# A change to a kernel

A Trainium2 kernel in raw Bass. Each change is traced through the code before it is run; then its result is given, and at the end why.

## The inputs

From the reference program:

~~~python
D_MODEL = 1024
BATCH = 1
SEQ = 512
DEPTH = 2
CHUNK = 64
MEM_LEN = 256
N_MIXERS = 4
GROUP_W = D_MODEL // N_MIXERS
POOL_GROUPS = 4
POOL_CH = GROUP_W // POOL_GROUPS
POOL_WINDOWS = (2, 4, 8, 16)
SCONV_W = 3
DIFF_HEADS = 4
DIFF_DV = GROUP_W // DIFF_HEADS
DIFF_DK = DIFF_DV // 2
ROT_DIMS = DIFF_DK // 4
ROPE_THETA = 500000.0
CONF_W = 31
X_HEADS = 4
X_HD = D_MODEL // X_HEADS
D_FF = ((8 * D_MODEL // 3 + 127) // 128) * 128
Q_BLOCK = 128
EPS = 1e-6
POOL_COLS = GROUP_W
SCONV_COLS = 3 * GROUP_W
DIFF_COLS = 3 * GROUP_W
CONF_COLS = 2 * GROUP_W
IN_COLS = POOL_COLS + SCONV_COLS + DIFF_COLS + CONF_COLS
SPLITS = [POOL_COLS, POOL_COLS + SCONV_COLS, POOL_COLS + SCONV_COLS + DIFF_COLS]
kernel_name = "hybrid_parallel_group_streaming_encoder"
_drawn_inputs = setup_inputs
def setup_inputs(seed: int = 0) -> dict:
    key = jax.random.key(seed)
    ks = iter(jax.random.split(key, 64))
    def nrm(shape, scale):
        return scale * jax.random.normal(next(ks), shape, jnp.float32)
    def gain(shape):
        return 1.0 + nrm(shape, 0.02)
    L, D, F, G = DEPTH, D_MODEL, D_FF, GROUP_W
    return {
        "x": nrm((BATCH, SEQ, D), 1.0),
        "mem": nrm((BATCH, MEM_LEN, D), 1.0),
        "positions": jnp.broadcast_to(jnp.arange(SEQ, dtype=jnp.int32), (BATCH, SEQ)),
        "f1_pre_g": gain((L, D)),
        "f1_w_gate": nrm((L, D, F), D ** -0.5),
        "f1_w_up": nrm((L, D, F), D ** -0.5),
        "f1_w_down": nrm((L, F, D), F ** -0.5),
        "f1_post_g": gain((L, D)),
        "mix_pre_g": gain((L, D)),
        "w_in": nrm((L, D, IN_COLS), D ** -0.5),
        "pool_w": nrm((L, POOL_GROUPS, POOL_CH, POOL_CH), POOL_CH ** -0.5),
        "pool_scale": gain((L, G)),
        "sconv_w": nrm((L, SCONV_W, G), SCONV_W ** -0.5),
        "lam_q1": nrm((L, DIFF_DK), 0.1),
        "lam_k1": nrm((L, DIFF_DK), 0.1),
        "lam_q2": nrm((L, DIFF_DK), 0.1),
        "lam_k2": nrm((L, DIFF_DK), 0.1),
        "diff_subln_g": gain((L, DIFF_DV)),
        "conf_dw_w": nrm((L, CONF_W, G), CONF_W ** -0.5),
        "conf_dw_b": nrm((L, G), 0.02),
        "conf_ln_g": gain((L, G)),
        "conf_ln_b": nrm((L, G), 0.02),
        "w_o": nrm((L, D, D), D ** -0.5),
        "mix_post_g": gain((L, D)),
        "x_pre_g": gain((L, D)),
        "x_mem_g": gain((L, D)),
        "x_wq": nrm((L, D, D), D ** -0.5),
        "x_wk": nrm((L, D, D), D ** -0.5),
        "x_wv": nrm((L, D, D), D ** -0.5),
        "x_wo": nrm((L, D, D), D ** -0.5),
        "x_post_g": gain((L, D)),
        "f2_pre_g": gain((L, D)),
        "f2_w_gate": nrm((L, D, F), D ** -0.5),
        "f2_w_up": nrm((L, D, F), D ** -0.5),
        "f2_w_down": nrm((L, F, D), F ** -0.5),
        "f2_post_g": gain((L, D)),
    }
def setup_inputs(seed=0):
    import zlib
    import numpy as np
    out = dict(_drawn_inputs(seed))
    spreads = {}
    factors = {'f1_pre_g': 2.69,
     'f1_post_g': 3.856,
     'pool_scale': 5.801,
     'lam_q2': 3.022,
     'diff_subln_g': 6.017,
     'conf_dw_b': 3.923,
     'conf_ln_g': 7.132,
     'conf_ln_b': 8.0,
     'mix_post_g': 3.094,
     'x_pre_g': 3.68,
     'x_post_g': 3.664,
     'f2_pre_g': 5.297,
     'f2_post_g': 22.463}
    for name, (base, spread) in spreads.items():
        noise = np.random.default_rng([zlib.crc32(name.encode()), seed]).standard_normal(out[name].shape)
        drawn = base * np.exp(spread * noise) if base else spread * noise
        out[name] = __import__('jax').numpy.asarray(drawn.astype(out[name].dtype))
    for name, factor in factors.items():
        out[name] = (out[name] * factor).astype(out[name].dtype)
    return out
~~~

## The kernel

This version passes the check below. Parts that the changes do not touch are left out, as marked.

~~~python
import math
from contextlib import ExitStack
import numpy as np
import concourse.bass as bass
from concourse import mybir
F32, F32R, I32 = mybir.dt.float32, mybir.dt.float32r, mybir.dt.int32
ALU, ACT, AX = mybir.AluOpType, mybir.ActivationFunctionType, mybir.AxisListType
P, D, SEQ, DEPTH, MEM, FF = 128, 1024, 512, 2, 256, 2816
KD, KF, KFH = D // P, FF // P, FF // P // 2
EPS = 1e-6
POOL_WINDOWS = (2, 4, 8, 16)
SCW, CFW = 3, 31
DIFF_DK, DIFF_DV, DIFF_H, X_H, X_HD, CHUNK = 32, 64, 4, 4, 256, 64
ROT, THETA = DIFF_DK // 4, 500000.0
# ... lines 15 to 17 left out
BASE, NB = {}, 0
for _n, _k in SIZES:
    BASE[_n] = NB
    NB += _k
DT, NDT = {}, 0
for _n, _k in (("f1gu", 2 * KF), ("f1dn", KD), ("win", 18), ("wo", KD), ("qx", KD), ("xo", KD),
               ("f2gu", 2 * KF), ("f2dn", KD)):
    DT[_n] = NDT
# ... lines 26 to 31 stand in the diff
               ("f2_post_g", KD), ("pool_scale", 2), ("sconv_w", 2 * SCW), ("subln", 1),
               ("conf_w", 2 * CFW), ("conf_b", 2), ("ln_g", 2), ("ln_b", 2)):
    PAR[_n] = NPAR
    NPAR += _k
C_ID, C_FREQ, C_SIGN, C_INVW, C_EDGE, C_ROW = 0, 128, 129, 130, 132, 164
NCONST = C_ROW + 128 + CHUNK
(S_PRE1, S_MEM, S_POST1, S_PRE2, S_LN, S_POST2, S_PRE3, S_POST3, S_PRE4, S_POST4), NSTAT = range(10), 10
H_PRE1, H_PRE2, H_MIX, H_PRE3, H_OX, H_PRE4, NH = 0, 8, 16, 22, 30, 38, 46
# ... lines 40 to 46 stand in the diff
    ctx = ExitStack()
    with ctx:
        place = [(nc.sbuf_base + 63) // 64 * 64]
        def at(name, shape, dt, where=None):
            n = int(np.prod(shape[1:])) * 4
            off = place[0] if where is None else where
            t = nc.alloc_sbuf_tensor_at(name, shape, dt, offset=off)
            if where is None:
                place[0] += (n + 31) // 32 * 32
            return t
# ... lines 57 to 62 left out
        w_hi = at("w_hi", [P, RING, KFH, P], F32R)
        w_lo = at("w_lo", [P, RING, KFH, P], F32R)
        mem_hi = at("mem_hi", [P, KD, MEM], F32R)
        mem_lo = at("mem_lo", [P, KD, MEM], F32R)
        const = at("const", [P, NCONST], F32)
        ones = at("ones", [P, P], F32)
# ... lines 69 to 75 stand in the diff
        r_mem = at("r_mem", [P, MEM], F32)
        r_pre = at("r_pre", [P, SEQ], F32)
# ... lines 78 to 84 stand in the diff
        att_s = at("att_s", [P, 2, 3, 4], F32)
        ident = const[:, C_ID:C_ID + P]
        r_at = place[0]
        hid_hi = at("hid_hi", [P, KF, SEQ], F32R)
        hid_lo = at("hid_lo", [P, KF, SEQ], F32R)
# ... lines 90 to 100 left out
        kx = r_alloc("kx", [P, KD, MEM])
# ... lines 102 to 104 left out
        vx = at("vx", [P, MEM // P, D], F32, vx_at)
# ... lines 106 to 119 left out
        upad = r_alloc("upad", [P, 2, CFW - 1 + SEQ])
# ... lines 121 to 124 left out
        sqx = at("sqx", [P, KD, SEQ], F32, p_at)
# ... lines 126 to 132 left out
        y_r = at("y_r", [P, KD, SEQ], F32, cross_at)
        px = r_alloc("px", [P, 2, X_H, MEM])
        pxt = r_alloc("pxt", [P, 2, X_H, SEQ])
        assert rp[0] <= place[0]
# ... lines 137 to 144 stand in the diff
            return ctx.enter_context(nc.semaphore(name))
        w_loaded = [sem("w_loaded0"), sem("w_loaded1")]
# ... lines 147 to 153 stand in the diff
        silu_done, prod_done = sem("silu_done"), sem("prod_done")
        hid_hi_done, hid_lo_done = sem("hid_hi_done"), sem("hid_lo_done")
        consts_in, x_in, poolw_in = sem("consts_in"), sem("x_in"), sem("poolw_in")
        mem_in, pos_in, mem_n, mem_hi_done, mem_lo_done = sem("mem_in"), sem("pos_in"), sem("mem_n"), sem("mem_hi_done"), sem("mem_lo_done")
# ... lines 158 to 164 stand in the diff
        v_tr, v_tok, vx_tr, vx_tok = sem("v_tr"), sem("v_tok"), sem("vx_tr"), sem("vx_tok")
        a_s, a_max, a_exp, a_mix, a_tr, a_trc, a_pv = (sem(n) for n in ("a_s", "a_max", "a_exp", "a_mix", "a_tr", "a_trc", "a_pv"))
        o_sq, o_out, o_tr, yc_hi, yc_lo = (sem(n) for n in ("o_sq", "o_out", "o_tr", "yc_hi", "yc_lo"))
        x_s, x_max, x_exp, x_nrm, x_tr, x_trc, x_pv = (sem(n) for n in ("x_s", "x_max", "x_exp", "x_nrm", "x_tr", "x_trc", "x_pv"))
        stored = sem("stored")
        def g(name, i=0):
            return par[:, PAR[name] + i:PAR[name] + i + 1]
# ... lines 172 to 179 stand in the diff
            with sp.Fori(0, DEPTH) as l:
                def load(p, s, kc, src):
                    sp.wait_ge(w_lo_done, 2 * p + s + 1)
                    sp.dma_start(w_in_f32[:, s, 0:kc, :], src.rearrange("p (k m) -> p k m", k=kc))\
                        .then_inc(w_loaded[s], 16)
                def loads(lo, n, kc, dram, first):
                    with sp.Fori(0, n // 2) as j:
                        for s in range(2):
                            load(l * (NB // 2) + lo // 2 + j, s, kc,
                                 dram[bass.ds(l * (NB - 4 * KD if kc == KD else 4 * KD) + first + 2 * j + s, 1), :, :]
                                 .rearrange("a p n -> (a p) n"))
                loads(BASE["f1gu"], 2 * KF, KD, w8_d, 0)
                for s in range(2):
                    load(l * (NB // 2) + BASE["f1dn"] // 2, s, KFH,
                         wd_d[bass.ds(l * 4 * KD + s, 1), :, :].rearrange("a p n -> (a p) n"))
# ... lines 195 to 228 stand in the diff
                            pe.wait_ge(act_tiles, l * NAT + (KD if name == "vx" else 0) + 2 * j + s + 1)
                        else:
# ... lines 231 to 238 stand in the diff
                            product(s, width, (l * (NB // 2) + BASE[name] // 2 + j, s), (0, KD), rhs, True, True, chunk)
                    peel = after != (None, None)
                    if peel:
                        for sem_, value in inputs:
                            pe.wait_ge(sem_, value)
                        for s in range(2):
                            tile(0, s, chunk if s == 0 else None)
                            if after[s]:
                                after[s]()
                    with pe.Fori(1 if peel else 0, n_tiles // 2) as j:
                        if not peel:
                            for sem_, value in inputs:
                                pe.wait_ge(sem_, value)
                        for s in range(2):
                            tile(j, s)
                def h_rhs(k):
                    return h_hi[:, k, :], h_lo[:, k, :]
                def hid_rhs(k):
                    return hid_hi[:, k, :], hid_lo[:, k, :]
                def mem_rhs(k):
                    return mem_hi[:, k, :], mem_lo[:, k, :]
                def sums(no, n, width, tiles, bank=B_STAT):
                    for m in range(n):
                        for c in range(width // P):
                            mm = pe.matmul(ps[:, bank, c:c + 1], tiles(m)[:, c * P:(c + 1) * P], ones[:, 0:1],
                                           start=(m == 0 and c == 0), stop=(m == n - 1), skip_group_check=True)
                    mm.then_inc(stat_sum, 1)
                def spread(no, width=SEQ, bank=B_BC):
                    pe.wait_ge(stat_diag, l * NSTAT + no + 1)
                    pe.matmul(ps[:, bank, 0:width], ones[:, :], diag[:, 0:width // P, :], start=True, stop=True)\
# ... lines 269 to 274 stand in the diff
                    pe.wait_ge(ysq_ready, (l * 4 + nth) * KD + KD + RING)
                    pe.wait_ge(ysq_used, (l * 4 + nth) * NY + NY + RING)
                    sums(no, 2, SEQ, lambda m: (acc[:, :], epi[:, 1, :])[m])
                def mem_sums():
                    pe.wait_ge(sq_ready, l * 6 + 2)
# ... lines 280 to 290 stand in the diff
                    for c in range(QB):
                        mm = pe.transpose(ps[:, 4 + t, c * P:(c + 1) * P], vt[:, t, c * P:(c + 1) * P], ident)
                    mm.then_inc(v_tr, 1)
                pe.wait_ge(u_ready, l + 1)
                pe.wait_ge(dve_tiles, l * NDT + DT["win"] + 18 + RING)
                for t in range(2):
                    mm = pe.matmul(ps[:, 0, :], mean256[:, :], u[:, t, :], start=(t == 0), stop=(t == 1))
                mm.then_inc(mu_done, 1)
                def scores(n):
                    qb, h = n // DIFF_H, n % DIFF_H
                    keys = (qb + 1) * P
                    if n == 0:
                        pe.wait_ge(r_ready, l * NSTAT + S_PRE2 + 1)
                        pe.wait_ge(v_tok, l * 2 + 2)
                        pe.wait_ge(qk_ready, l * 4 + 4)
                    if n >= 2:
                        pe.wait_ge(a_exp, l * NUNIT + n - 1)
                    for c in range(2):
                        f = (2 * h + c) * DIFF_DK
                        t, r = f // P, f % P
                        bank = 2 + 2 * (n % 2) + c
                        pe.matmul(ps[:, bank, 0:keys], qk[r:r + DIFF_DK, t, qb * P:(qb + 1) * P],
                                  qk[r:r + DIFF_DK, 2 + t, 0:keys], start=True, stop=False)
                        mm = pe.matmul(ps[:, bank, keys - CHUNK:keys], const[r:r + 1, C_ROW:C_ROW + P],
                                       const[r:r + 1, C_ROW + P:C_ROW + P + CHUNK], start=False, stop=True)
                    mm.then_inc(a_s, 1)
                def mix_transpose(n):
# ... lines 318 to 320 left out
                    for k in range(n // DIFF_H + 1):
                        mm = pe.transpose(ps[:, 6, k * P:(k + 1) * P], amix[:, n % 2, k * P:(k + 1) * P], ident)
                    mm.then_inc(a_tr, 1)
                def values(n):
# ... lines 325 to 330 left out
                    for k in range(qb + 1):
                        mm = pe.matmul(ps[:, (7, 1)[qb % 2], h * DIFF_DV:(h + 1) * DIFF_DV],
                                       amix_t[:, n % 2, k * P:(k + 1) * P], v[:, k, h * DIFF_DV:(h + 1) * DIFF_DV],
                                       start=(k == 0), stop=(k == qb))
                    mm.then_inc(a_pv, 1)
                def out_transpose(qb):
# ... lines 337 to 339 left out
                    for t in range(2):
                        mm = pe.transpose(ps[:, 0, t * P:(t + 1) * P], oc[:, t * P:(t + 1) * P], ident)
                    mm.then_inc(o_tr, 1)
                for t in range(NUNIT + 5):
                    if t < NUNIT:
                        scores(t)
                    if 2 <= t <= NUNIT + 1:
                        mix_transpose(t - 2)
# ... lines 348 to 353 stand in the diff
                        sums(S_LN, 2, SEQ, lambda m: epi[:, m, :], bank=0)
                    if t == 6:
                        spread(S_LN, bank=1)
                    if t == NUNIT + 1:
                        pe.wait_ge(mixed, l * 2 + 2)
                        pe.wait_ge(poolw_in, l * 16 + 16)
                        pe.wait_ge(a_exp, l * NUNIT + NUNIT - 1)
                        for i in range(2):
# ... lines 362 to 370 stand in the diff
                    if n >= 2:
                        pe.wait_ge(vx_tok, l * 4 + n - 1)
                    for f in range(4):
                        mm = pe.transpose(ps[:, 2 + n % 2, f * P:(f + 1) * P],
                                          vxt[:, 4 * (n % 2) + f, (n // 2) * P:(n // 2 + 1) * P], ident)
                    mm.then_inc(vx_tr, 1)
                pe.wait_ge(dve_tiles, l * NDT + DT["qx"] + KD + RING)
                pe.wait_ge(vx_tok, l * 4 + 4)
                pe.wait_ge(r_ready, l * NSTAT + S_PRE3 + 1)
                for t in range(QB + 2):
                    if t < QB:
                        if t >= 2:
                            pe.wait_ge(x_exp, l * QB + t - 1)
                        for h in range(X_H):
                            for c in range(2):
                                mm = pe.matmul(ps[:, 2 + 2 * (t % 2) + h // 2, (h % 2) * MEM:(h % 2 + 1) * MEM],
                                               qx[:, 2 * h + c, t * P:(t + 1) * P], kx[:, 2 * h + c, :],
                                               start=(c == 0), stop=(c == 1))
                        mm.then_inc(x_s, 1)
                    if t >= 2:
# ... lines 391 to 393 left out
                        for mc in range(2):
                            for h in range(X_H):
                                mm = pe.transpose(ps[:, 6 + mc, h * P:(h + 1) * P],
                                                  px[:, t % 2, h, mc * P:(mc + 1) * P], ident)
                        mm.then_inc(x_tr, 1)
                pe.wait_ge(x_trc, l * QB + QB)
                for n in range(2 * X_H):
                    if n >= 2:
                        pe.wait_ge(h_lo_done, l * NH + H_OX + n - 1)
                    for mc in range(2):
                        mm = pe.matmul(ps[:, n % 2, :], vx[:, mc, n * P:(n + 1) * P], pxt[:, mc, n // 2, :],
# ... lines 405 to 419 stand in the diff
            with act.Fori(0, DEPTH) as l:
                LB = l * (NB // 2)
                def prep(p, s, kc):
                    act.wait_ge(w_loaded[s], (LB + p + 1) * 16)
# ... lines 424 to 438 stand in the diff
                def y_square(name, m, s):
                    act.wait_ge(dve_tiles, l * NDT + DT[name] + m + 1 + RING)
                    act.wait_ge(ysq_used, (l * 4 + POST[name][1]) * NY + m - 1 + RING)
                    act.activation(epi[:, s, :], ps[:, s, :], ACT.Square).then_inc(ysq_ready, 1)
                def ffn(n, no):
                    base = BASE[f"f{n}gu"] // 2
                    fi = l * 2 * KF + (n - 1) * KF
                    def pair(j, kc, first=False):
# ... lines 447 to 451 left out
                        act.wait_ge(dve_tiles, l * NDT + DT[f"f{n}gu"] + 2 * j + 1 + RING)
# ... lines 453 to 479 left out
                def out_project(name):
                    with act.Fori(0, KD // 2) as j:
                        for s in range(2):
                            prep(BASE[name] // 2 + j + 1, s, KD)
                            y_square(name, 2 * j + s, s)
                def memory_project(name, dst, post, no, gain):
                    hi_after = {2: (0,), 3: (1,), 4: (2, 3), 5: (4,), 6: (5, 6), 7: (7,)}
                    for m in range(KD):
                        prep(BASE[name] // 2 + m // 2 + 1, m % 2, KD)
                        act.activation(dst[:, m, :], ps[:, m % 2, 0:MEM], ACT.Copy).then_inc(act_tiles, 1)
                        if m == 1:
                            take_r(post, r_post)
                        for c in hi_after.get(m, ()):
                            x_hi(no, gain, c)
                    x_squares()
                act.wait_ge(par_ready, l + 1)
                prep(0, 0, KD)
# ... lines 497 to 503 stand in the diff
                def sines(t):
                    act.wait_ge(trig_arg, l + 1)
# ... lines 506 to 512 left out
                for j in range(9):
# ... lines 514 to 517 left out
                    if j == 2:
                        act.wait_ge(dve_tiles, l * NDT + DT["win"] + 4 + RING)
# ... lines 520 to 607 left out
                for n in range(2 * X_H):
                    act.wait_ge(x_pv, l * 2 * X_H + n + 1)
                    act.activation(h_hi[:, n, :], ps[:, n % 2, :], ACT.Copy).then_inc(h_hi_done, 1)
                out_project("xo")
# ... lines 612 to 618 stand in the diff
        @block.gpsimd
        def _(pool):
            pool.memset(ones[:], 1.0)
            pool.memset(mean256[:], 1.0 / (2 * P))
            pool.drain()
            pool.sem_inc(setup_p, 1)
            pool.sem_inc(w_lo_done, RING)
            pool.sem_inc(ysq_used, RING)
            with pool.Fori(0, DEPTH) as l:
                LB = l * (NB // 2)
                def prep(p, s, kc):
                    pool.wait_ge(w_hi_done, 2 * (LB + p) + s + 1)
                    pool.tensor_tensor(w_lo[:, s, 0:kc, :], w_in_f32[:, s, 0:kc, :],
                                       w_hi[:, s, 0:kc, :].bitcast(F32), ALU.subtract).then_inc(w_lo_done, 1)
                def add_square(name, m, s):
                    first = isinstance(m, int) and m == 1
# ... lines 635 to 658 left out
                def out_project(name):
                    def pair(j, first=False, last=False):
                        for s in range(2):
                            prep(BASE[name] // 2 + j + 1, s, KD)
                            if not (first and s == 0 or last and s == 1):
                                add_square(name, 2 * j + s, s)
                    pair(0, first=True)
# ... lines 666 to 673 stand in the diff
                pool.memset(za[:, :, 0:PAD], 0.0)
                pool.memset(zb[:, :, 0:PAD], 0.0)
# ... lines 676 to 679 left out
                pool.sem_inc(pads_done, 1)
# ... lines 681 to 691 left out
                        pool.wait_ge(dve_tiles, l * NDT + DT["win"] + 14 + RING)
                        pool.tensor_tensor(cpad[:, :, SCW - 1:], cg[:], xs[:], ALU.mult).then_inc(c_done, 1)
                pool.wait_ge(dve_tiles, l * NDT + DT["win"] + 18 + RING)
# ... lines 695 to 710 left out
                pool.sem_inc(pool_sums, 1)
                out_project("wo")
                for m in range(KD):
                    prep(BASE["vx"] // 2 + m // 2 + 1, m % 2, KD)
                with pool.Fori(0, KD // 2) as j:
# ... lines 716 to 728 stand in the diff
            def rsqrt(src, n, count):
                hv, r, w = stat[:, 0, 0:n], stat[:, 1, 0:n], stat[:, 2, 0:n]
                dve.tensor_scalar(w, src, 1.0 / count, EPS, ALU.mult, ALU.add)
# ... lines 732 to 735 left out
                for _ in range(3):
# ... lines 737 to 739 left out
                    dve.drain()
                    stt(r, w, 1.5, r, ALU.add, ALU.mult)
# ... lines 742 to 750 stand in the diff
            dve.drain()
            dve.tensor_reduce(lam_s[:], lam_p[:], AX.X, ALU.add)
            dve.drain()
            dve.sem_inc(lam_arg, 1)
            for l in range(DEPTH):
# ... lines 756 to 760 left out
                c = par_all[:, l, PAR["subln"]:PAR["subln"] + 1]
                dve.tensor_scalar(c, c, 1.0 - (0.8 - 0.6 * math.exp(-0.3 * l)), None, ALU.mult)
            dve.wait_ge(lam_exp, 1)
            for l in range(DEPTH):
# ... lines 765 to 770 stand in the diff
                    if gain is None:
                        dve.tensor_tensor(h_lo[:, m_dst, :], in0, hi, ALU.subtract).then_inc(h_lo_done, 1)
                    else:
                        stt(h_lo[:, m_dst, :], in0, gain, hi, ALU.mult, ALU.subtract).then_inc(h_lo_done, 1)
                def factors(no, width, count, bank=B_STAT):
                    n = width // P
                    dve.wait_ge(stat_sum, l * NSTAT + no + 1)
                    rsqrt(ps[:, bank, 0:n], n, count)
# ... lines 779 to 799 stand in the diff
                                      par[:, bass.ds(PAR[gain] + 2 * j + s, 1)], None, ALU.mult).then_inc(dve_tiles, 1)
                def ffn_in(n):
                    tile0 = l * NB + BASE[f"f{n}gu"]
                    fi = l * 2 * KF + (n - 1) * KF
                    with dve.Fori(0, KF) as j:
                        dve.wait_ge(r_ready, l * NSTAT + (S_PRE1, S_PRE4)[n - 1] + 1)
                        dve.wait_ge(w_used, tile0 + 2 * j + 1 + RING)
                        dve.tensor_tensor(epi[:, 0, :], ps[:, 0, :], r_pre[:], ALU.mult).then_inc(dve_tiles, 1)
                        dve.wait_ge(w_used, tile0 + 2 * j + 2 + RING)
                        dve.tensor_tensor(epi[:, 1, :], ps[:, 1, :], r_pre[:], ALU.mult).then_inc(dve_tiles, 1)
# ... lines 810 to 812 left out
                        dve.drain()
                        dve.wait_ge(hid_hi_done, fi + j + 1)
# ... lines 815 to 832 stand in the diff
                c1 = math.floor(two_pi * 2 ** 9) / 2 ** 9
                c2 = math.floor((two_pi - c1) * 2 ** 22) / 2 ** 22
# ... lines 835 to 892 left out
                half = ROT // 2
                swap = [i + half if i < half else i - half if i < ROT else i for i in range(32)]
                per_tile = -(-(CFW - 1) // 13)
                done_taps = 0
                for i in range(18):
                    dve.wait_ge(w_used, l * NB + BASE["win"] + i + 1 + RING)
                    dve.tensor_tensor(dests[i], ps[:, i % 2, :], r_pre[:], ALU.mult).then_inc(dve_tiles, 1)
# ... lines 900 to 904 left out
                            dve.tensor_scalar(u[:, t, :], upad[:, t, CFW - 1:CFW - 1 + SEQ], g("conf_w", 2 * (CFW - 1) + t),
                                              g("conf_b", t), ALU.mult, ALU.add)
# ... lines 907 to 909 left out
                        for r in range(4):
                            dve.stream_shuffle(rope[:, r, :], qk[:, r, :], swap).then_inc(rope_shuf, 1)
# ... lines 912 to 921 stand in the diff
                                dve.sem_inc(u_ready, 1)
                    if i == 16:
                        for r in range(4):
                            dve.wait_ge(rope_mul, l * 4 + r + 1)
                            dve.tensor_tensor(qk[:, r, :], qk[:, r, :], rope[:, r, :], ALU.add).then_inc(qk_ready, 1)
# ... lines 927 to 947 left out
                for t in range(NUNIT + 5):
# ... lines 949 to 995 left out
                    if t == 6:
                        dve.wait_ge(r_ready, l * NSTAT + S_LN + 1)
# ... lines 998 to 1000 left out
                    if t == 9:
                        for i in range(2):
                            dve.wait_ge(h_hi_done, l * NH + H_MIX + i + 1)
                            lo_of(2 + i, bg[:, i, :])
                    if t in (10, 13):
                        pooled((10, 13).index(t))
                    if t == NUNIT + 2:
# ... lines 1008 to 1019 stand in the diff
                        dve.wait_ge(r_ready, l * NSTAT + S_PRE3 + 1)
                        dve.wait_ge(w_used, l * NB + BASE["qx"] + 2 * j + s + 1 + RING)
                        dve.tensor_tensor(qx[:, bass.ds(2 * j + s, 1), :], ps[:, s, :], r_pre[:], ALU.mult).then_inc(dve_tiles, 1)
# ... lines 1023 to 1037 left out
                            e = dve.tensor_scalar(px[:, n % 2, h, :], px[:, n % 2, h, :], att_s[:, n % 2, 2, h:h + 1], None, ALU.mult)
                        e.then_inc(x_nrm, 1)
                for n in range(2 * X_H):
# ... lines 1041 to 1054 stand in the diff
    return w.transpose(0, 4, 1, 3, 2, 5).reshape(L, -1, P, kc * P)
def _columns(a):
# ... lines 1057 to 1076 left out
def kernel(**a):
# ... lines 1078 to 1080 left out
    win = a["w_in"]
    G = 2 * P
    win = np.concatenate([win[:, :, i * G:(i + 1) * G] for i in (7, 8, 4, 5, 6, 1, 3, 2, 0)], axis=2)
# ... lines 1084 to 1089 left out
    par = np.concatenate([_columns(a[n]) for n in ("f1_pre_g", "f1_post_g", "mix_pre_g", "mix_post_g", "x_pre_g", "x_mem_g",
# ... lines 1091 to 1093 left out
    poolw = np.zeros((DEPTH, P, 2, P), np.float32)
# ... lines 1095 to 1112 left out
~~~

## The check

Each version is built for the chip and then run in the instruction-level simulator with its race detector on. The run must end, and the outputs must be finite and agree with the reference within bounds. A version can fail by a data race, a semaphore race, a deadlock, NaN or inf, wrong values, a read of memory that it has not written, or a refusal by the build. The simulator fills memory that was never written with NaN and refuses most reads of bytes that still belong to an earlier tile.

## Change 1, to the kernel above

~~~diff
--- before.py
+++ after.py
@@ -26,6 +26,7 @@
     NDT += _k
 NAT = 2 * KD
 RING = 2
+WARM_UP = 6
 PAR, NPAR = {}, 0
 for _n, _k in (("f1_pre_g", KD), ("f1_post_g", KD), ("mix_pre_g", KD), ("mix_post_g", KD),
                ("x_pre_g", KD), ("x_mem_g", KD), ("x_post_g", KD), ("f2_pre_g", KD),
@@ -40,7 +41,7 @@
 POST = {"f1dn": (S_POST1, 0), "wo": (S_POST2, 1), "xo": (S_POST3, 2), "f2dn": (S_POST4, 3)}
 NY = KD - 1
 XD = {S_PRE2: 0, S_PRE3: 4, S_PRE4: 8, S_PRE1: 11}
-NXD, X0 = 15, 4
+NXD, NXP, X0 = 14, 2, 3
 NUNIT = QB * DIFF_H
 DIFF_SCALE, X_SCALE = DIFF_DK ** -0.5, X_HD ** -0.5
 def build(nc, x_d, mem_d, pos_d, w8_d, wd_d, par_d, poolw_d, lam_d, const_d, out_d):
@@ -69,7 +70,7 @@
         mean256 = at("mean256", [P, P], F32)
         cos_t = at("cos_t", [P, SEQ], F32)
         sin_t = at("sin_t", [P, SEQ], F32)
-        par_all = at("par_all", [P, DEPTH, NPAR], F32)
+        par_all = at("par_all", [P, DEPTH + 1, NPAR], F32)
         par = at("par", [P, NPAR], F32)
         neg_lam = at("neg_lam", [P, DEPTH], F32)
         neg_lam_l = at("neg_lam_l", [P, 1], F32)
@@ -78,7 +79,9 @@
         r_post = at("r_post", [P, SEQ], F32)
         e0_at = place[0]
         epi = at("epi", [P, 2, SEQ], F32)
+        acc_at = place[0]
         acc = at("acc", [P, SEQ], F32)
+        poolw = at("poolw", [P, 2, P], F32, acc_at)
         diag = at("diag", [P, QB, P], F32)
         warm = at("warm", [P, 1], F32)
         stat = at("stat", [P, 4, 4], F32)
@@ -137,8 +140,6 @@
         lam_in = at("lam_in", [P, DEPTH, 4, DIFF_DK], F32, r_at)
         lam_s = at("lam_s", [P, 2 * DEPTH], F32, r_at + SEQ * 4)
         lam_p = at("lam_p", [P, DEPTH, 2, DIFF_DK], F32, r_at + SEQ * 4 + 64)
-        poolw = at("poolw", [P, 2, P], F32, place[0])
-        assert place[0] + 2 * P * 4 <= nc.sbuf_usable_end, place[0]
         ps = ctx.enter_context(nc.psum_tensor("ps", [P, 8, 512], F32))
         B_STAT, B_BC = 6, 7
         def sem(name):
@@ -147,7 +148,7 @@
         w_hi_done, w_lo_done, w_used = sem("w_hi_done"), sem("w_lo_done"), sem("w_used")
         dve_tiles, act_tiles = sem("dve_tiles"), sem("act_tiles")
         h_hi_done, h_lo_done = sem("h_hi_done"), sem("h_lo_done")
-        sq_ready, r_ready = sem("sq_ready"), sem("r_ready")
+        sq_ready, sq_ready_p, r_ready = sem("sq_ready"), sem("sq_ready_p"), sem("r_ready")
         ysq_ready, ysq_used = sem("ysq_ready"), sem("ysq_used")
         stat_sum, stat_diag, stat_bc = sem("stat_sum"), sem("stat_diag"), sem("stat_bc")
         x_ready, x_ready_p = sem("x_ready"), sem("x_ready_p")
@@ -158,7 +159,7 @@
         par_ready, setup_p, trig_arg, trig_done = (sem(n) for n in ("par_ready", "setup_p", "trig_arg", "trig_done"))
         lam_arg, lam_exp = sem("lam_arg"), sem("lam_exp")
         tanh_done, c_done, pads_done = sem("tanh_done"), sem("c_done"), sem("pads_done")
-        pool_sums, mixed, pool_y, pool_y_out = (sem(n) for n in ("pool_sums", "mixed", "pool_y", "pool_y_out"))
+        pool_sums, mixed, pool_y = (sem(n) for n in ("pool_sums", "mixed", "pool_y"))
         yb_ready, u_ready, mu_done, xc_ready = sem("yb_ready"), sem("u_ready"), sem("mu_done"), sem("xc_ready")
         ln_ready, yd_ready = sem("ln_ready"), sem("yd_ready")
         rope_shuf, rope_mul, qk_ready = sem("rope_shuf"), sem("rope_mul"), sem("qk_ready")
@@ -172,8 +173,7 @@
         block = ctx.enter_context(nc.Block())
         @block.sync
         def _(sp):
-            sp.dma_start(x[:], x_d).then_inc(x_in, 16)
-            sp.dma_start(par_all[:], par_d).then_inc(consts_in, 16)
+            sp.dma_start(par_all[:, 0:DEPTH, :], par_d).then_inc(consts_in, 16)
             sp.dma_start(const[:], const_d).then_inc(consts_in, 16)
             sp.dma_start(lam_in[:], lam_d.to_broadcast([P, DEPTH * 4 * DIFF_DK])
                          .rearrange("p (l a k) -> p l a k", l=DEPTH, a=4)).then_inc(consts_in, 16)
@@ -195,34 +195,48 @@
                 sp.wait_ge(w_used, l * NB + 2 * KF + RING)
                 sp.dma_start(mem_f32[:], mem_d).then_inc(mem_in, 16)
                 sp.dma_start(pos_i[:], pos_d.to_broadcast([P, SEQ])).then_inc(pos_in, 16)
-                sp.wait_ge(pool_y_out, l + 1)
+                loads(BASE["f1dn"] + 2, 2 * KD - 2, KFH, wd_d, 2)
+                loads(BASE["kx"], KD, KD, w8_d, 2 * KF)
+                sp.wait_ge(stat_sum, l * NSTAT + S_POST1 + 1)
                 sp.dma_start(poolw[:], poolw_d[bass.ds(l, 1), :, :, :].rearrange("a p t n -> (a p) t n"))\
                     .then_inc(poolw_in, 16)
-                loads(BASE["f1dn"] + 2, 2 * KD - 2, KFH, wd_d, 2)
-                loads(BASE["kx"], BASE["f2dn"] - BASE["kx"], KD, w8_d, 2 * KF)
+                loads(BASE["win"], BASE["f2dn"] - BASE["win"], KD, w8_d, 2 * KF + KD)
                 loads(BASE["f2dn"], 2 * KD, KFH, wd_d, 2 * KD)
-            sp.wait_ge(x_ready, DEPTH * NXD + X0)
-            sp.wait_ge(x_ready_p, DEPTH)
-            sp.dma_start(out_d, x[:]).then_inc(stored, 16)
-            sp.wait_ge(stored, 16)
+            for i in (0, 1, 3, 2):
+                if i == KD // 2 - 1:
+                    sp.wait_ge(x_ready_p, DEPTH * NXP + 1)
+                else:
+                    sp.wait_ge(x_ready, (DEPTH - 1) * NXD + XD[S_PRE1] + X0 + i + 1)
+                sp.dma_start(out_d[:, 2 * i:2 * i + 2, :], x[:, 2 * i:2 * i + 2, :]).then_inc(stored, 16)
+            sp.wait_ge(stored, 16 * (KD // 2))
         @block.tensor
         def _(pe):
             pe.sem_inc(w_used, RING)
             pe.wait_ge(setup_p, 1)
+            for _ in range(WARM_UP):
+                pe.matmul(ps[:, 5, :], ones[:, :], ones[:].rearrange("p (o n) -> p o n", o=1)
+                          .to_broadcast([P, SEQ // P, P]), start=True, stop=True)
             with pe.Fori(0, DEPTH) as l:
                 def product(bank, width, p, kcs, rhs, first, last, chunk=None):
                     s = p[1]
-                    pe.wait_ge(w_lo_done, 2 * p[0] + s + 1 + RING)
-                    for k in range(kcs[1] - kcs[0]):
-                        hi, lo = rhs(kcs[0] + k)
+                    n_k = kcs[1] - kcs[0]
+                    pe.wait_ge(w_hi_done, 2 * p[0] + s + 1)
+                    for k in range(n_k):
                         if chunk is not None:
                             pe.wait_ge(h_lo_done, chunk + k + 1)
-                        for n, (a, b) in enumerate(((w_hi, hi), (w_hi, lo), (w_lo, hi))):
-                            mm = pe.matmul(ps[:, bank, 0:width], a[:, s, k, :], b,
-                                           start=(first and k == 0 and n == 0),
-                                           stop=(last and k == kcs[1] - kcs[0] - 1 and n == 2))
+                        for n, operand in enumerate(rhs(kcs[0] + k)):
+                            pe.matmul(ps[:, bank, 0:width], w_hi[:, s, k, :], operand,
+                                      start=(first and k == 0 and n == 0), stop=False)
+                    pe.wait_ge(w_lo_done, 2 * p[0] + s + 1 + RING)
+                    for k in range(n_k):
+                        mm = pe.matmul(ps[:, bank, 0:width], w_lo[:, s, k, :], rhs(kcs[0] + k)[0],
+                                       start=False, stop=(last and k == n_k - 1))
                     mm.then_inc(w_used, 1)
-                def project(name, n_tiles, rhs, inputs, width=SEQ, kf=False, chunk=None, after=(None, None)):
+                def keep_warm(n):
+                    for _ in range(n):
+                        pe.matmul(ps[:, 5, :], ones[:, :], ones[:].rearrange("p (o n) -> p o n", o=1)
+                                  .to_broadcast([P, SEQ // P, P]), start=True, stop=True)
+                def project(name, n_tiles, rhs, inputs, width=SEQ, inputs_kf=None, chunk=None, after=(None, None)):
                     by_act = name in ("kx", "vx")
                     def tile(j, s, chunk=None):
                         if by_act:
@@ -231,8 +245,9 @@
                             pe.wait_ge(dve_tiles, l * NDT + DT[name] + 2 * j + s + 1)
                         if name in POST:
                             pe.wait_ge(ysq_ready, (l * 4 + POST[name][1]) * KD + 2 * j + s + 1)
-                        if kf:
+                        if inputs_kf is not None:
                             for half in range(2):
+                                pe.wait_ge(hid_lo_done, inputs_kf + half * KFH + KFH)
                                 product(s, width, (l * (NB // 2) + BASE[name] // 2 + 2 * j + s, half),
                                         (half * KFH, half * KFH + KFH), rhs, half == 0, half == 1)
                         else:
@@ -269,6 +284,8 @@
                         .then_inc(stat_bc, 1)
                 def x_sums(no, nth):
                     pe.wait_ge(sq_ready, l * 6 + nth)
+                    if no in (S_PRE1, S_PRE4):
+                        pe.wait_ge(sq_ready_p, l * 2 + (1 if no == S_PRE1 else 2))
                     sums(no, KD, SEQ, lambda m: sqx[:, m, :])
                 def y_sums(name):
                     no, nth = POST[name]
@@ -280,11 +297,10 @@
                     sums(S_MEM, KD, MEM, lambda m: mem_sq[:, m, :])
                 project("f1gu", 2 * KF, h_rhs, [], chunk=l * NH + H_PRE1,
                         after=(lambda: x_sums(S_PRE1, 1), lambda: spread(S_PRE1)))
-                project("f1dn", KD, hid_rhs, [(hid_lo_done, l * 2 * KF + KF)], kf=True,
+                project("f1dn", KD, hid_rhs, [], inputs_kf=l * 2 * KF,
                         after=(mem_sums, lambda: spread(S_MEM, MEM)))
-                y_sums("f1dn")
                 project("kx", KD, mem_rhs, [(mem_lo_done, l * KD + KD), (dve_tiles, l * NDT + DT["f1dn"] + KD + RING)],
-                        width=MEM, after=(None, lambda: spread(S_POST1)))
+                        width=MEM, after=(lambda: y_sums("f1dn"), lambda: spread(S_POST1)))
                 project("win", 18, h_rhs, [(act_tiles, l * NAT + KD + RING)], chunk=l * NH + H_PRE2,
                         after=(lambda: x_sums(S_PRE2, 3), lambda: spread(S_PRE2)))
                 for t in range(2):
@@ -348,6 +364,8 @@
                     if 3 <= t <= NUNIT + 2:
                         values(t - 3)
                     if t >= 8 and (t - 8) % 4 == 0:
+                        if t == NUNIT + 4:
+                            keep_warm(5)
                         out_transpose((t - 8) // 4)
                     if t == 4:
                         pe.wait_ge(sq_ready, l * 6 + 4)
@@ -362,9 +380,8 @@
                             pe.matmul(ps[:, 2 + i, :], poolw[:, i, :], zb[:, i, PAD:PAD + SEQ], start=True, stop=True)\
                                 .then_inc(pool_y, 1)
                 project("wo", KD, h_rhs, [(yc_lo, l * QB + QB), (h_lo_done, l * NH + H_MIX + 6)])
-                y_sums("wo")
                 project("vx", KD, mem_rhs, [(dve_tiles, l * NDT + DT["wo"] + KD + RING)], width=MEM,
-                        after=(None, lambda: spread(S_POST2)))
+                        after=(lambda: y_sums("wo"), lambda: spread(S_POST2)))
                 project("qx", KD, h_rhs, [(act_tiles, l * NAT + 2 * KD + RING)], chunk=l * NH + H_PRE3,
                         after=(lambda: x_sums(S_PRE3, 5), lambda: spread(S_PRE3)))
                 for n in range(4):
@@ -405,15 +422,24 @@
                                        start=(mc == 0), stop=(mc == 1))
                     mm.then_inc(x_pv, 1)
                 project("xo", KD, h_rhs, [(h_lo_done, l * NH + H_OX + KD)])
+                keep_warm(2)
                 y_sums("xo")
+                keep_warm(3)
                 spread(S_POST3)
+                keep_warm(5)
                 project("f2gu", 2 * KF, h_rhs, [], chunk=l * NH + H_PRE4,
                         after=(lambda: x_sums(S_PRE4, 6), lambda: spread(S_PRE4)))
-                project("f2dn", KD, hid_rhs, [(hid_lo_done, l * 2 * KF + 2 * KF)], kf=True)
+                project("f2dn", KD, hid_rhs, [], inputs_kf=l * 2 * KF + KF)
+                keep_warm(2)
                 y_sums("f2dn")
+                keep_warm(3)
                 spread(S_POST4)
+                keep_warm(5)
         @block.scalar
         def _(act):
+            for i in range(2):
+                c = slice(i * KD // 2, (i + 1) * KD // 2)
+                act.dma_start(x[:, c, :], x_d[:, c, :]).then_inc(x_in, 16)
             act.sem_inc(ysq_ready, RING)
             act.wait_ge(lam_arg, 1)
             act.activation(lam_s[:], lam_s[:], ACT.Exp).then_inc(lam_exp, 1)
@@ -424,15 +450,13 @@
                     act.wait_ge(w_used, 2 * (LB + p) + s + 1)
                     act.activation(w_hi[:, s, 0:kc, :], w_in_f32[:, s, 0:kc, :], ACT.Copy).then_inc(w_hi_done, 1)
                 def x_hi(no, gain, m):
-                    if no == S_PRE4 and m >= KD - 2:
-                        act.wait_ge(x_ready_p, l + 1)
+                    if no in (S_PRE1, S_PRE4) and m >= KD - 2:
+                        act.wait_ge(x_ready_p, l * NXP + (1 if no == S_PRE1 else 2))
                     else:
                         act.wait_ge(x_ready, l * NXD + (XD[no] if no != S_PRE1 else XD[no] - NXD) + X0 + m // 2 + 1)
                     act.activation(h_hi[:, m, :], x[:, m, :], ACT.Copy, scale=g(gain, m)).then_inc(h_hi_done, 1)
-                def x_squares():
-                    for m in range(KD):
-                        e = act.activation(sqx[:, m, :], x[:, m, :], ACT.Square)
-                    e.then_inc(sq_ready, 1)
+                def x_squares(n=KD):
+                    act.activation(sqx[:, 0:n, :], x[:, 0:n, :], ACT.Square).then_inc(sq_ready, 1)
                 def take_r(no, dst, width=SEQ, bank=B_BC):
                     act.wait_ge(stat_bc, l * NSTAT + no + 1)
                     act.activation(dst[:], ps[:, bank, 0:width], ACT.Copy).then_inc(r_ready, 1)
@@ -497,7 +521,7 @@
                 prep(0, 1, KD)
                 for m in range(KD):
                     x_hi(S_PRE1, "f1_pre_g", m)
-                x_squares()
+                x_squares(KD - 2)
                 ffn(1, S_PRE1)
                 act.wait_ge(mem_in, l * 16 + 16)
                 act.activation(mem_sq[:], mem_f32[:], ACT.Square).then_inc(sq_ready, 1)
@@ -612,7 +636,7 @@
                 take_r(S_POST3, r_post)
                 for m in range(KD):
                     x_hi(S_PRE4, "f2_pre_g", m)
-                x_squares()
+                x_squares(KD - 2)
                 ffn(2, S_PRE4)
                 ffn_out(2, [])
                 take_r(S_POST4, r_post)
@@ -666,8 +690,21 @@
                     with pool.Fori(1, KD // 2 - 1) as j:
                         pair(j)
                     pair(KD // 2 - 1, last=True)
+                def update_x(no, y):
+                    pool.wait_ge(r_ready, l * NSTAT + no + 1)
+                    last = y[:, KD - 2:KD, :]
+                    pool.tensor_tensor(last, last, r_post[:].rearrange("p (o n) -> p o n", o=1)
+                                       .to_broadcast([P, 2, SEQ]), ALU.mult)
+                    pool.drain()
+                    pool.tensor_tensor(x[:, KD - 2:KD, :], x[:, KD - 2:KD, :], last, ALU.add).then_inc(x_ready_p, 1)
+                    pool.drain()
+                def x_squares():
+                    last = x[:, KD - 2:KD, :]
+                    pool.tensor_tensor(sqx[:, KD - 2:KD, :], last, last, ALU.mult).then_inc(sq_ready_p, 1)
                 prep(0, 0, KD)
                 prep(0, 1, KD)
+                pool.wait_ge(x_ready_p, l * NXP + 1)
+                x_squares()
                 ffn(1)
                 for m in range(KD):
                     prep(BASE["kx"] // 2 + m // 2 + 1, m % 2, KD)
@@ -716,13 +753,10 @@
                     prep(BASE["qx"] // 2 + j + 1, 0, KD)
                     prep(BASE["qx"] // 2 + j + 1, 1, KD)
                 out_project("xo")
-                pool.wait_ge(r_ready, l * NSTAT + S_POST3 + 1)
-                last = y_r[:, KD - 2:KD, :]
-                pool.tensor_tensor(last, last, r_post[:].rearrange("p (o n) -> p o n", o=1)
-                                   .to_broadcast([P, 2, SEQ]), ALU.mult)
-                pool.drain()
-                pool.tensor_tensor(x[:, KD - 2:KD, :], x[:, KD - 2:KD, :], last, ALU.add).then_inc(x_ready_p, 1)
+                update_x(S_POST3, y_r)
+                x_squares()
                 ffn(2)
+                update_x(S_POST4, y)
         @block.vector
         def _(dve):
             stt = dve.scalar_tensor_tensor
@@ -742,9 +776,6 @@
                     dve.drain()
             dve.sem_inc(dve_tiles, RING)
             dve.sem_inc(act_tiles, RING)
-            dve.sem_inc(pool_y_out, 1)
-            dve.wait_ge(x_in, 16)
-            dve.sem_inc(x_ready, X0)
             dve.wait_ge(consts_in, 48)
             for a in range(2):
                 dve.tensor_tensor(lam_p[:, :, a, :], lam_in[:, :, 2 * a, :], lam_in[:, :, 2 * a + 1, :], ALU.mult)
@@ -765,6 +796,15 @@
                 stt(neg_lam[:, l:l + 1], lam_s[:, 2 * l + 1:2 * l + 2], -(0.8 - 0.6 * math.exp(-0.3 * l)),
                     lam_s[:, 2 * l:2 * l + 1], ALU.add, ALU.subtract)
             dve.drain()
+            dve.tensor_copy(par_all[:, DEPTH, :], par_all[:, 0, :])
+            dve.tensor_copy(par[:], par_all[:, 0, :])
+            dve.drain()
+            dve.sem_inc(par_ready, 1)
+            dve.wait_ge(x_in, 16)
+            dve.sem_inc(x_ready, KD // 4)
+            dve.wait_ge(x_in, 32)
+            dve.sem_inc(x_ready, X0 - KD // 4)
+            dve.sem_inc(x_ready_p, 1)
             with dve.Fori(0, DEPTH) as l:
                 def lo_of(m_dst, in0, gain=None):
                     hi = h_hi[:, m_dst, :].bitcast(F32)
@@ -779,21 +819,29 @@
                     dve.tensor_tensor(diag[:, 0:n, :], ident.rearrange("p (o n) -> p o n", o=1).to_broadcast([P, n, P]),
                                       stat[:, 1, 0:n].rearrange("p (n o) -> p n o", o=1).to_broadcast([P, n, P]),
                                       ALU.mult).then_inc(stat_diag, 1)
+                def x_lo(first_h, gain, m):
+                    dve.wait_ge(h_hi_done, l * NH + first_h + m + 1)
+                    lo_of(m, x[:, m, :], g(gain, m))
                 def pre_norm(no, first_h, gain):
                     for m in range(KD):
-                        dve.wait_ge(h_hi_done, l * NH + first_h + m + 1)
-                        lo_of(m, x[:, m, :], g(gain, m))
+                        x_lo(first_h, gain, m)
                     factors(no, SEQ, D)
+                def update_x(y, i):
+                    c = slice(2 * i, 2 * i + 2)
+                    dve.tensor_tensor(y[:, c, :], y[:, c, :], r_post[:].rearrange("p (o n) -> p o n", o=1)
+                                      .to_broadcast([P, 2, SEQ]), ALU.mult)
+                    dve.drain()
+                    dve.tensor_tensor(x[:, c, :], x[:, c, :], y[:, c, :], ALU.add).then_inc(x_ready, 1)
                 def post_norm(name, y, pairs=KD // 2):
                     no = POST[name][0]
                     factors(no, SEQ, D)
+                    if name == "f2dn":
+                        dve.tensor_copy(par[:], par_all[:, bass.ds(l + 1, 1), :])
+                        dve.drain()
+                        dve.sem_inc(par_ready, 1)
                     dve.wait_ge(r_ready, l * NSTAT + no + 1)
                     for i in range(pairs):
-                        c = slice(2 * i, 2 * i + 2)
-                        dve.tensor_tensor(y[:, c, :], y[:, c, :], r_post[:].rearrange("p (o n) -> p o n", o=1)
-                                          .to_broadcast([P, 2, SEQ]), ALU.mult)
-                        dve.drain()
-                        dve.tensor_tensor(x[:, c, :], x[:, c, :], y[:, c, :], ALU.add).then_inc(x_ready, 1)
+                        update_x(y, i)
                 def take_y(name, j, s, gain, y, kf=False):
                     dve.wait_ge(w_used, l * NB + BASE[name] + (4 * j + 2 * s + 2 if kf else 2 * j + s + 1) + RING)
                     dve.tensor_scalar(y[:, bass.ds(2 * j + s, 1), :], ps[:, s, :],
@@ -815,18 +863,13 @@
                         dve.tensor_tensor(hid_lo[:, bass.ds(j, 1), :], epi[:, 1, :],
                                           hid_hi[:, bass.ds(j, 1), :].bitcast(F32), ALU.subtract).then_inc(hid_lo_done, 1)
                         dve.drain()
-                def out_project(name, gain, pairs=KD // 2):
+                def out_project(name, gain):
                     with dve.Fori(0, KD // 2) as j:
                         for s in range(2):
                             take_y(name, j, s, gain, y_r)
                     dve.drain()
-                    post_norm(name, y_r, pairs)
-                dve.drain()
-                dve.tensor_copy(par[:], par_all[:, bass.ds(l, 1), :])
+                pre_norm(S_PRE1, H_PRE1, "f1_pre_g")
                 dve.tensor_copy(neg_lam_l[:], neg_lam[:, bass.ds(l, 1)])
-                dve.drain()
-                dve.sem_inc(par_ready, 1)
-                pre_norm(S_PRE1, H_PRE1, "f1_pre_g")
                 ffn_in(1)
                 ang_, k, kh, kl = ang[:, 0, :], ang[:, 1, :], ang[:, 2, :], ang[:, 3, :]
                 two_pi = 2 * math.pi
@@ -912,10 +955,10 @@
                     if i >= 5:
                         n = min(per_tile, CFW - 1 - done_taps)
                         if n > 0:
-                            with dve.Fori(done_taps, done_taps + n) as tap:
+                            for tap in range(done_taps, done_taps + n):
                                 for t in range(2):
-                                    stt(u[:, t, :], upad[:, t, bass.ds(tap, SEQ)],
-                                        par[:, bass.ds(PAR["conf_w"] + t + 2 * tap, 1)], u[:, t, :], ALU.mult, ALU.add)
+                                    stt(u[:, t, :], upad[:, t, tap:tap + SEQ], g("conf_w", 2 * tap + t), u[:, t, :],
+                                        ALU.mult, ALU.add)
                                 dve.drain()
                             done_taps += n
                             if done_taps == CFW - 1:
@@ -1008,12 +1051,11 @@
                         for i in range(2):
                             dve.wait_ge(h_hi_done, l * NH + H_MIX + 2 + i + 1)
                             lo_of(i, ps[:, 2 + i, :], g("pool_scale", i))
-                        dve.drain()
-                        dve.sem_inc(pool_y_out, 1)
                         for i in range(2):
                             dve.wait_ge(h_hi_done, l * NH + H_MIX + 4 + i + 1)
                             lo_of(6 + i, u[:, i, :])
                 out_project("wo", "mix_post_g")
+                post_norm("wo", y_r)
                 pre_norm(S_PRE3, H_PRE3, "x_pre_g")
                 with dve.Fori(0, KD // 2) as j:
                     for s in range(2):
@@ -1041,14 +1083,19 @@
                     dve.wait_ge(h_hi_done, l * NH + H_OX + n + 1)
                     lo_of(n, ps[:, n % 2, :])
                 dve.drain()
-                out_project("xo", "x_post_g", KD // 2 - 1)
-                pre_norm(S_PRE4, H_PRE4, "f2_pre_g")
+                out_project("xo", "x_post_g")
+                post_norm("xo", y_r, 2)
+                for m in range(KD):
+                    x_lo(H_PRE4, "f2_pre_g", m)
+                    if m == 1:
+                        update_x(y_r, 2)
+                factors(S_PRE4, SEQ, D)
                 ffn_in(2)
                 with dve.Fori(0, KD // 2) as j:
                     for s in range(2):
                         take_y("f2dn", j, s, "f2_post_g", y, True)
                 dve.drain()
-                post_norm("f2dn", y)
+                post_norm("f2dn", y, KD // 2 - 1)
 def _blocks(w, kc):
     L, K, N = w.shape
     w = w.reshape(L, K // (kc * P), kc, P, N // P, P)
~~~

### Trace

1. Hunks in order.
- Constants: NXD 14, NXP 2, X0 3, WARM_UP 6.
- `par_all` gains a third row. `poolw` moves onto `acc`. `sq_ready_p` is added and `pool_y_out` is removed.
- SP: `x` load removed, `poolw` load moved behind `stat_sum`, the store is split in four.
- PE: warm matmuls in bank 5; `product` does the `w_hi` passes, then the `w_lo` pass; `inputs_kf` waits per half; `y_sums` of f1dn and wo moves behind tile 0 of kx and vx.
- ACT: two `x` DMAs on `x_in`; `x_hi` and `x_squares` altered.
- Pool: `update_x`, and squares of tiles 6 and 7 into `sqx`.
- DVE: `par` copied at the end of a layer, two waits on `x_in`, x updates split with Pool, conv taps unrolled.

2. Are the `x_ready` counts right? Initially 2 + 1 = 3. Per layer DVE adds 4 (POST1), 4 (POST2), 3 (POST3), 3 (POST4) = 14 = NXD. PRE1 at l=0 waits for 11-14+3+m//2+1, so 1, 2, 3 for m = 0, 2, 4. At l=1 it waits for 15, 16, 17, and 3+14 = 17. The store waits for 14+11+3+i+1 = 29, 30, 31, and the total is 31. Closed.

3. `x_ready_p`: DVE makes it 1, Pool makes it 2 and 3 in layer 0, 4 and 5 in layer 1. ACT waits for 1, 2, 3, 4; SP for `DEPTH * NXP + 1` = 5. `sq_ready_p` rises by two per layer and PE waits for l*2+1 and l*2+2. Closed.

4. `par`: rows 0 and 1 come from DRAM, row 2 from `tensor_copy(par_all[:, DEPTH, :], par_all[:, 0, :])`. The last layer reads row l+1 = 2, written and drained. `par_ready` is 1 before the loop and l+2 after layer l; ACT waits for l+1. The overwrite follows `factors`, hence `stat_sum` of POST4, which follows every ACT square and the Pool sums. Closed.

5. `poolw` on `acc`: 1024 of 2048 bytes. The DMA waits for `stat_sum >= l*10+3`, the f1dn sums that read `acc`. In wo, Pool writes `acc` again only after squares of wo tiles, which follow the pool_y matmuls in PE order. Can SP block? The eight kx loads precede that wait, and `y_sums("f1dn")` needs only kx tile 0, the f1dn squares and Pool's sums of them. Closed for the printed lines.

6. Warm matmuls: bank 5, `ones` written before `setup_p`. Bank 5 also holds odd score units. At t=20 the transposes and values of unit 15 have passed, so its exponentials were read. After xo, `x_trc` at QB covers the cross scores. The stride-0 moving operand is a free-dim pattern of 4x128 = 512 columns, one bank. Closed.

7. `product`: the `w_hi` wait is 2*p+s+1, the same as Pool uses; the `w_lo` wait adds RING for its initial value. The first half has start on k=0, n=0, and the second half ends with stop. For f1dn at l=0, half 0 waits for 11 and half 1 for 22 of `hid_lo_done`. No start occurs in the middle of a group. Closed.

8. The `x` input. ACT issues, back to back:
`act.dma_start(x[:, c, :], x_d[:, c, :]).then_inc(x_in, 16)` for chunks 0..3, then for chunks 4..7. Nothing is waited for in between. DVE then does `dve.wait_ge(x_in, 16)` and `dve.sem_inc(x_ready, KD // 4)`, which announces chunks 0..3.
Does 16 mean the first DMA? Each has 128 partitions, so up to 16 engines post +1 each as they finish. With 15 posts from the first and one from the second the sum is 16, while one engine's share of the first has not landed. Being on one queue does not help: the Trainium skill's DMA page says that completion is not FIFO per issuing engine, and that two in-flight DMAs sharing a semaphore can satisfy an intermediate wait too early.
Could an earlier wait shield it? DVE waits for `consts_in` 48 first, which counts other DMAs, from SP. That does not order these two. `x_hi` for m=0 then waits for `x_ready` 1 and reads `x[:, 0, :]`, with only this chain behind it. The wait for 32 is sound; the wait for 16 can be met by different increments. The suspicion stands. The old code had one DMA on `x_in`, and `consts_in` is waited for only at its total.

9. The four stores also share `stored`, but the only wait is for 64, the total. Sound.

10. The moved `y_sums("wo")`. Formerly it stood before vx and waited for all squares. Now vx tile 0 writes bank 0 first. Who still reads bank 0? ACT `y_square` of wo tile 6, on `ps[:, 0, :]`. Waits of vx tile 0 ahead of its first matmul: `act_tiles` (kx copies), `dve_tiles` for all of wo (DVE reads only), `w_hi_done` for vx slot 0. ACT's `out_project` at j=3 runs prep(vx, 0), y_square(6), prep(vx, 1), y_square(7). So the `w_hi_done` that tile 0 needs comes before y_square(6). wo tile 7 waited for `ysq_ready` 16 in layer 0, with 8 squares of f1dn and RING 2 included, that is squares 0..5. DVE's take of tile 7 waits only for `w_used`.
Nothing orders y_square(6) before the vx tile 0 write in bank 0. This is a second fault: a race on a PSUM bank. Tile 1 is protected, since `y_sums` in `after[0]` waits for every square. The same question for kx rests on `ffn_out`, which is left out.

11. `sqx` by Pool: at l=0 it comes after `x_ready_p` 1, which DVE posts after the lambda work that may use the same region. Later, Pool writes `sqx[:, 6:8]` while DVE may still use `y` or `y_r`; their addresses are left out, so this stays undecided.

12. Conv taps: tap 0..29 as Python integers, column 2*tap+t; same bytes as before, drain kept. Closed.

13. Ranking. The wait for `x_in` 16 with two DMAs in flight is met first, before the layer loop, and does not depend on left-out lines. The bank 0 overlap of wo and vx comes much later, in layer 0. Counts, `par` and `poolw` close. The forecast is a semaphore race on `x_in`; if that were tolerated, a data race in bank 0 would be next.

Verdict before the run: it fails with a semaphore race (chance of passing: 14 in 100).

### Result

The version failed with a semaphore race.

~~~text
SemaphoreRace: DVE (I-5213) waits for semaphore $124 x_in >= 16, which can be met by Activation (I-2930) (incremented it to 16) and also by Activation (I-2931) (incremented it to 32): on hardware the wait may pass after either.
~~~

## Trying a fix

Step 8 names it: I-2930 and I-2931 are the two Activation loads of x, and DVE's I-5213 waits for 16 on the `x_in` they share. Each load needs its own semaphore. Step 10's bank 0 hazard, likely at kx too, needs a wait for square 6.

~~~diff
--- before.py
+++ after.py
@@ -155,5 +155,5 @@
         silu_done, prod_done = sem("silu_done"), sem("prod_done")
         hid_hi_done, hid_lo_done = sem("hid_hi_done"), sem("hid_lo_done")
-        consts_in, x_in, poolw_in = sem("consts_in"), sem("x_in"), sem("poolw_in")
+        consts_in, x_in, poolw_in = sem("consts_in"), [sem("x_in0"), sem("x_in1")], sem("poolw_in")
         mem_in, pos_in, mem_n, mem_hi_done, mem_lo_done = sem("mem_in"), sem("pos_in"), sem("mem_n"), sem("mem_hi_done"), sem("mem_lo_done")
         par_ready, setup_p, trig_arg, trig_done = (sem(n) for n in ("par_ready", "setup_p", "trig_arg", "trig_done"))
@@ -300,5 +300,6 @@
                 project("f1dn", KD, hid_rhs, [], inputs_kf=l * 2 * KF,
                         after=(mem_sums, lambda: spread(S_MEM, MEM)))
-                project("kx", KD, mem_rhs, [(mem_lo_done, l * KD + KD), (dve_tiles, l * NDT + DT["f1dn"] + KD + RING)],
+                project("kx", KD, mem_rhs, [(mem_lo_done, l * KD + KD), (dve_tiles, l * NDT + DT["f1dn"] + KD + RING),
+                                            (ysq_ready, l * 4 * KD + KD - 1 + RING)],
                         width=MEM, after=(lambda: y_sums("f1dn"), lambda: spread(S_POST1)))
                 project("win", 18, h_rhs, [(act_tiles, l * NAT + KD + RING)], chunk=l * NH + H_PRE2,
@@ -381,5 +382,6 @@
                                 .then_inc(pool_y, 1)
                 project("wo", KD, h_rhs, [(yc_lo, l * QB + QB), (h_lo_done, l * NH + H_MIX + 6)])
-                project("vx", KD, mem_rhs, [(dve_tiles, l * NDT + DT["wo"] + KD + RING)], width=MEM,
+                project("vx", KD, mem_rhs, [(dve_tiles, l * NDT + DT["wo"] + KD + RING),
+                                            (ysq_ready, (l * 4 + 1) * KD + KD - 1 + RING)], width=MEM,
                         after=(lambda: y_sums("wo"), lambda: spread(S_POST2)))
                 project("qx", KD, h_rhs, [(act_tiles, l * NAT + 2 * KD + RING)], chunk=l * NH + H_PRE3,
@@ -440,5 +442,5 @@
             for i in range(2):
                 c = slice(i * KD // 2, (i + 1) * KD // 2)
-                act.dma_start(x[:, c, :], x_d[:, c, :]).then_inc(x_in, 16)
+                act.dma_start(x[:, c, :], x_d[:, c, :]).then_inc(x_in[i], 16)
             act.sem_inc(ysq_ready, RING)
             act.wait_ge(lam_arg, 1)
@@ -801,7 +803,7 @@
             dve.drain()
             dve.sem_inc(par_ready, 1)
-            dve.wait_ge(x_in, 16)
+            dve.wait_ge(x_in[0], 16)
             dve.sem_inc(x_ready, KD // 4)
-            dve.wait_ge(x_in, 32)
+            dve.wait_ge(x_in[1], 16)
             dve.sem_inc(x_ready, X0 - KD // 4)
             dve.sem_inc(x_ready_p, 1)
~~~

Each `x_in` semaphore now has one DMA and one wait for its full 16, so no other increment can meet it. The added `ysq_ready` waits cover squares 0 to 6 before bank 0 is written; the older code waited for all eight at the same place, so no new deadlock is expected. One more semaphore is used. The main risk is a hidden fault in left-out lines, such as the overlap of `sqx` with `y` or `y_r`. Chance of passing: 70 in 100.

The patched version passed the check.

The run confirms that the patched version passes; it was not run on a chip. The split of `x_in` cures the reported fault and keeps both loads in flight. The try says that each load needs its own semaphore, which is stricter than the rule: one shared semaphore with a single wait for 32 would also be sound. The split is what lets the first half be announced while the second load is still in flight. The `ysq_ready` waits were not tested alone, so no run shows that either is needed. The vx wait closes step 10's printed gap and gives up overlap of tile 0 with square 6. The kx wait guesses at the left-out `ffn_out` and may only add order.

## Why change 1 failed

The deciding rule is on the Trainium skill's DMA page: each engine that takes part posts its own increment, and only a DMA's full count says that its data has landed. A wait below the total of two DMAs in flight therefore identifies neither.

In the original kernel one DMA fed `x_in`, so 16 was the total.

A chip can be harmed. `x_hi` for the first tile has only this chain behind its read of `x`, so it could read SBUF that the first DMA has not filled. Such a stale read was not run.

The trace in hindsight. Step 8 decided it.

The message settles that question only. Step 10's second fault, `y_square` of wo tile 6 against the vx tile 0 write in bank 0, was never reported, and no version was run with `x_in` split and that gap left open. Its printed order holds on recount. The patched version's wait for vx is `ysq_ready` at 17 in layer 0: 8 squares of f1dn, 7 of wo and RING 2. For f1dn the wait is 9, but step 10 stopped at the left-out `ffn_out`, so whether that wait was needed stays open.

Step 11 rested on left-out addresses, including its "same region" for the lambda work. The passing run does not settle that for the chip.

To carry over. When one load is split into several DMAs in flight on one semaphore, check every wait below the total: it identifies no particular DMA, even if all were issued from one queue. When a block of sums with waits is moved behind a matmul tile, list which bank readers those waits had covered.
